# A change to a kernel

A Trainium2 kernel in raw Bass for eight cores. Each change is traced through the code before it is run; then its result is given, and at the end why.

## The inputs

From the reference program:

~~~python
D_MODEL = 2048
BATCH = 16
SEQ = 2048
DEPTH = 2
WIDTH_POOL = D_MODEL // 4
WIDTH_CONV = (3 * D_MODEL) // 8
WIDTH_SGU = D_MODEL - WIDTH_POOL - WIDTH_CONV
POOL_WINDOWS = (2, 4, 8, 16)
N_POOL_GROUPS = len(POOL_WINDOWS)
POOL_GROUP_DIM = WIDTH_POOL // N_POOL_GROUPS
CONV_WIDTH = 31
N_SGU_HEADS = 6
SGU_HEAD_DIM = WIDTH_SGU // N_SGU_HEADS
CHUNK = 128
D_FF = 4 * D_MODEL
IN_WIDTH = WIDTH_POOL + 2 * WIDTH_CONV + 2 * WIDTH_SGU
N_MOD = 6
LN_EPS = 1e-5
ALPHA = (2.0 * DEPTH) ** 0.25
BETA = (8.0 * DEPTH) ** -0.25
MOD_INIT = 0.5
kernel_name = 'hybrid_pool_conv_sgu_deepnorm_block'
def setup_inputs(seed: int = 0) -> dict:
    key = jax.random.key(seed)
    ks = jax.random.split(key, 24)
    f32 = jnp.float32
    nrm = lambda k, shape, s: jax.random.normal(k, shape, f32) * s
    L, D = DEPTH, D_MODEL
    return {
        'x': nrm(ks[0], (BATCH, SEQ, D), 1.0),
        'c': nrm(ks[1], (BATCH, D), 1.0),
        'w_mod': nrm(ks[2], (L, D, N_MOD * D), MOD_INIT * D ** -0.5),
        'b_mod': nrm(ks[3], (L, N_MOD * D), 0.02),
        'w_in': nrm(ks[4], (L, D, IN_WIDTH), D ** -0.5),
        'w_pool': nrm(ks[5], (L, N_POOL_GROUPS, POOL_GROUP_DIM, POOL_GROUP_DIM), POOL_GROUP_DIM ** -0.5),
        'ls_pool': 1.0 + nrm(ks[6], (L, WIDTH_POOL), 0.02),
        'conv_w': nrm(ks[7], (L, CONV_WIDTH, WIDTH_CONV), CONV_WIDTH ** -0.5),
        'conv_b': nrm(ks[8], (L, WIDTH_CONV), 0.02),
        'ln_conv_g': 1.0 + nrm(ks[9], (L, WIDTH_CONV), 0.02),
        'ln_conv_b': nrm(ks[10], (L, WIDTH_CONV), 0.02),
        'w_sgu': nrm(ks[11], (L, N_SGU_HEADS, CHUNK, CHUNK), CHUNK ** -0.5),
        'b_sgu': 1.0 + nrm(ks[12], (L, N_SGU_HEADS, CHUNK), 0.02),
        'ln_sgu_g': 1.0 + nrm(ks[13], (L, WIDTH_SGU), 0.02),
        'ln_sgu_b': nrm(ks[14], (L, WIDTH_SGU), 0.02),
        'w_out': nrm(ks[15], (L, D, D), BETA * D ** -0.5),
        'ln_mix_g': 1.0 + nrm(ks[16], (L, D), 0.02),
        'ln_mix_b': nrm(ks[17], (L, D), 0.02),
        'w_ff1': nrm(ks[18], (L, D, D_FF), D ** -0.5),
        'w_ff2': nrm(ks[19], (L, D_FF, D), BETA * D_FF ** -0.5),
        'ln_ff_g': 1.0 + nrm(ks[20], (L, D), 0.02),
        'ln_ff_b': nrm(ks[21], (L, D), 0.02),
    }
~~~

## The kernel

This version passes the check below. Parts that the changes do not touch are left out, as marked.

~~~python
import numpy as np
import concourse.bass as bass
import concourse.mybir as mybir
from concourse.bass_utils import run_bass_kernel_spmd
from contextlib import ExitStack
F32 = mybir.dt.float32
BF16 = mybir.dt.bfloat16
U8 = mybir.dt.uint8
I32 = mybir.dt.int32
AF = mybir.ActivationFunctionType
ALU = mybir.AluOpType
D = 2048
KC = 16
T = 512
L_ALL = 2
SEQ = 2048
UE = 4096
ZE = 4096
CE = 2560
KE = 2048
NCV = 12
PIECE = 2048
NPIECE = 8
ALPHA = (2.0 * L_ALL) ** 0.25
EPS = 1e-5
EPSM = EPS / (ALPHA * ALPHA)
NCORES = 8
NGC = 192
NMU = NGC // 2
U_A, U_GV, U_ZU, U_OUT, U_F1, U_F2 = 0, 2, 8, 11, 19, 51
NU = 83
NSU = 56
NPASS = 4
NHX = 4
COL = {1: 0, 2: 1, 5: 2, 6: 3, 7: 4, 3: 5, 4: 6}
PPN = (("lncg", 6), ("lncb", 6), ("lnsg", 6), ("lnsb", 6), ("ls", 4),
       ("lnmg", 16), ("lnmb", 16), ("lnfg", 16), ("lnfb", 16), ("cb", 48))
NPP = L_ALL * sum(n for _, n in PPN)
HALO = 4
HW = 64 + HALO
SHM, S1M, GMA, SHF, S1F, GFA = range(6)
NBANK = 6
SUMB, SQB = 6, 7
class Sem:
    def __init__(self, h):
        self.h, self.n = h, 0
class Events:
    def __init__(self, old):
        self.old, self.new = old, {}
    def up(self, sem, by, *names):
        sem.n += by
        for name in names:
            assert name not in self.new, name
            self.new[name] = (sem.h, sem.n)
        return sem.h, by
    def at(self, name):
        if self.old is None:
            return None
        return self.old[name]
class Engine:
    def __init__(self, e, ev):
        self.e, self.ev, self.seen = e, ev, {}
    def wait_ge(self, name):
        got = self.ev.at(name)
        if got is not None and self.seen.get(got[0].name, 0) < got[1]:
            self.e.wait_ge(got[0], got[1])
            self.seen[got[0].name] = got[1]
class Plan:
    def __init__(self, npair):
        self.npair = npair
        self.raw = []
        self.units = []
        self.begin, self.end = {}, {}
        self.rr = 0
        self.uses = [0] * NBANK
        self.turns = {}
        self.f = 0
        self.ln = 0
        self.held = {}
    def bank(self):
        i = self.rr % NBANK
        self.rr += 1
        self.uses[i] += 1
        return i, self.uses[i]
    def turn(self, buf, *names):
        was = self.turns.get(buf, ())
        self.turns[buf] = names
        return was
    def unit(self, kind, g, store=False):
        i = len(self.units)
        self.units.append((kind, g, store))
        self.begin.setdefault(len(self.raw), []).append(i)
        return i
    def done(self, i, *names):
        self.end.setdefault(len(self.raw), []).append((i, names))
    def add(self, *step):
        self.raw.append(step)
    def steps(self):
        out, live, last = [], {}, {}
        freed, fetched, stored = {}, {}, set()
        self.place = {}
        issued = 0
        def fill():
            nonlocal issued
            while issued < len(self.units):
                kind, g, keep = self.units[issued]
                size = 1 if kind == "s" else 4
                busy = {p for i in live for p in self.place[i]}
                spots = [p for p in range(0, NPIECE, size) if not busy & set(range(p, p + size))]
                if not spots:
                    return
                lo = min(spots, key=lambda p: max(last.get(p + d, -1) for d in range(size)))
                cnt = fetched.get((kind, g), 0)
                fetched[(kind, g)] = cnt + 1
                how, store = "load", False
                if kind in ("m", "f"):
                    how = "cast"
                elif kind in ("w", "z"):
                    late = kind == "z" or g % NU < U_F1
                    how = "cast" if cnt <= late else "load"
                    store = how == "cast" and cnt == late
                if store:
                    stored.add(issued)
                self.place[issued] = tuple(range(lo, lo + size))
                was = sorted({w for p in self.place[issued] for w in freed.get(p, ())}, key=str)
                out.append(("unit", issued, kind, g, lo, how, store, was))
                for p in self.place[issued]:
                    last[p] = issued
                live[issued] = True
                issued += 1
        for n, step in enumerate(self.raw):
            for i in self.begin.get(n, ()):
                fill()
                assert issued > i, (i, issued, step)
            out.append(step)
            for i, names in self.end.get(n, ()):
                live.pop(i)
                for p in self.place[i]:
                    freed[p] = tuple(names) + ((("stored", i),) if i in stored else ())
                fill()
        assert issued == len(self.units)
        return out
class Bg:
    def __init__(self, items, s0, s1):
        self.items, self.s0, self.s1, self.done = items, s0, s1, 0
    def pump(self, i):
        want = len(self.items) * (i + 1 - self.s0) / float(self.s1 - self.s0)
        while self.done < len(self.items) and self.done < want:
            self.items[self.done]()
            self.done += 1
    def flush(self):
        while self.done < len(self.items):
            self.items[self.done]()
            self.done += 1
def make_plan(npair):
    P = Plan(npair)
    NP_ = L_ALL * npair
    def mod(u):
        i = P.unit("m", u)
        P.done(i, ("mod_pe", u))
        P.add("mod", u, i, P.bank())
    def stat(n, sub, b, oc, pos):
        si = pos % 2
        sqt = (si, P.turn(("sq", si), ("acq", n, sub, b, pos))) if pos > 0 else None
        prev = P.first.get(b)
        if pos == 0:
            P.first[b] = oc
        P.add("stat", n, sub, b, oc, pos, prev, sqt)
    P.first = {}
    def stats():
        i = P.ln
        P.ln += 1
        return i, P.turn("stat", ("ln_last", i)), P.turn(("t", 0), ("recip", i))
    def main_ln(n, sub, b, extra):
        idx = []
        def begin():
            idx.append(stats())
        items = [lambda: None, lambda: (begin(), P.add("sa", n, sub, b, idx[0])),
                 lambda: P.add("sb", idx[0], float(D), 1), lambda: None, lambda: P.add("sc", idx[0][0])]
        for kc in range(KC):
            items.append(lambda kc=kc: P.add("norm", n, sub, b, kc, idx[0][0]))
            if extra[kc] is not None:
                items.append(extra[kc])
        return items
    def ln_mix(n, b):
        return main_ln(n, 0, b, [lambda kc=kc: P.add("h", n, 1, b, kc) for kc in range(KC)])
    def ln_ff(n, b):
        extra = [None] * KC
        for q in range(4):
            extra[q * 4 + 3] = lambda q=q: P.add("park", n, b, q)
        return main_ln(n, 1, b, extra)
    def hstream(n):
        def ld(i):
            P.add("hld", n, i, P.turn(("hx", i % NHX), ("h", n, 0, i // KC, i % KC)))
        def use(i):
            P.add("huse", n, i)
            if i + NHX < 2 * KC:
                ld(i + NHX)
        return [lambda: [ld(i) for i in range(NHX)]] + [lambda i=i: use(i) for i in range(2 * KC)]
    def plain_ff(n):
        return n % npair == 0
    def pair(n):
        l, p = n // npair, n % npair
        first = p == 0
        plain = plain_ff(n)
        ticks, att, bgs = [], {}, []
        def at(t, fn):
            att.setdefault(t, []).append(fn)
        def held(key, kind, g, begin):
            if begin:
                P.held[key] = P.unit(kind, g)
            return P.held[key]
        def gate(b, c):
            i = held("in", "w", l * NU + U_GV + c, b == 0)
            P.add("gate", n, b, c, i, P.bank(), P.turn(("ft", b), ("val", n, b, c)))
        def val(b, c):
            i = P.held["in"]
            if b == 1:
                P.done(i, ("val_pe", n, 1, c))
            P.add("val", n, b, c, i, P.bank(), P.turn(("hp", b), ("hs", n, b, c)))
        def cload(u):
            P.add("cload", n, u, "cast" if p < 2 else "load", p == 1)
        def conv(u):
            P.add("conv", n, u, P.bank(), P.turn(("co", u % 2), ("cs", n, u)))
            for v in (u + 1,) if u < 3 else (4, 5) if u == 3 else (u + 2,):
                if v < NCV:
                    cload(v)
        def csq(b, c):
            P.add("csq", n, b, c, P.turn(("hp", c % 2), ("cstat", n, b, c)))
        cln = {}
        def cstats(b, c):
            if c == 0:
                cln[b] = stats()
            P.add("cstat", n, b, c, cln[b])
        def conv_ln(b):
            def two(c):
                for k in (c, c + 1):
                    P.add("cnorm", n, b, k, cln[b][0], P.turn(("at", k % 2), ("silu", n, b, k)))
                for k in (c, c + 1):
                    P.add("silu", n, b, k)
            return [lambda: P.add("sb", cln[b], 768.0, 0), lambda: None, lambda: P.add("sc", cln[b][0])] + [
                lambda c=c: two(c) for c in range(0, 6, 2)]
        def pool(b, g):
            i = held("in", "w", l * NU + U_A + g // 2, g % 2 == 0 and b == 0)
            if g % 2 == 1 and b == 1:
                P.done(i, ("a_pe", n, b, g))
            P.add("a", n, b, g, i, P.bank(), P.turn(("at", b), ("pooled", n, b, g), ("ahalo", n, b, g)),
                  P.turn(("ft", 0), ("pooled", n, b, g)), P.turn(("ft", 1), ("pooled", n, b, g)))
        def zv(b, tb, i3):
            i = held("z", "z", l * 3 + i3, b == 0 and tb == 0)
            if b == 1 and tb == 3:
                P.done(i, ("zv_pe", n, b, tb, i3))
            P.add("zv", n, b, tb, i3, i, P.bank())
        def zu(b, h):
            i = held("in", "w", l * NU + U_ZU + h // 2, h % 2 == 0 and b == 0)
            if h % 2 == 1 and b == 1:
                P.done(i, ("zu_pe", n, b, h))
            P.add("zu", n, b, h, i, P.bank())
        def out(b, oc, begin, end):
            i = held("out", "w", l * NU + U_OUT + oc // 2, begin)
            if end:
                P.done(i, ("out_pe", n, b, oc))
            bank = P.bank()
            P.add("out", n, b, oc, i, bank)
            P.add("resid", n, 0, b, oc, bank, 0, True)
            stat(n, 0, b, oc, oc)
        def ff1(b, q, i, half, unit, names):
            j = half * 8 + i
            f = P.f % 2
            P.f += 1
            if names:
                P.done(unit, ("ff1_pe", n, q, b, j), *names[1:])
            P.add("ff1", n, q, b, j, half, unit, P.bank(), f, P.turn(("ft", f), ("f", n, q, b, j)))
        def ff2(b, q, i, half, unit, names):
            oc = half * 8 + i
            if names:
                P.done(unit, ("ff2_pe", n, q, b, oc), *names[1:])
            bank = P.bank()
            P.add("ff2", n, q, b, oc, half, unit, bank)
            P.add("resid", n, 1, b, oc, bank, q, q == NPASS - 1)
            if q == NPASS - 1:
                stat(n, 1, b, oc, 2 * i + half)
        def prep(su, unit):
            P.add("prep", l, su, unit, su % 2, P.turn(("st", su % 2), ("sstored", l, su)))
        def ff1_plain(q):
            def tick(i, b, half, begin, end):
                g = l * NU + U_F1 + q * 8 + i
                kind = "w" if q == 0 else "f"
                unit = held("ff", kind, g, begin)
                su = (q - 1) * 8 + i
                ff1(b, q, i, half, unit, end and ((0,) if q == 0 else (0, ("astored", l, su), ("prep", l, su))))
                if begin and q > 0:
                    prep(su, unit)
                if q == 0 and not plain and b == 1 and half == 1:
                    P.add("fcomb", n, q, i)
# ... lines 296 to 304 left out
        def ff2_plain(q):
            def tick(i, k):
                b, half = k % 2, k // 2
                g = l * NU + U_F2 + q * 8 + i
                su = 24 + q * 8 + i
                unit = held("ff", "f", g, k == 0)
                ff2(b, q, i, half, unit, (0, ("astored", l, su), ("prep", l, su)) if k == 3 else None)
                if k == 0:
                    prep(su, unit)
            for i in range(8):
                for k in range(4):
                    ticks.append(lambda i=i, k=k: tick(i, k))
        class Block:
            def __init__(self, typ, q, i):
                self.typ, self.q, self.i = typ, q, i
                self.su = (q - 1) * 8 + i if typ == 1 else 24 + q * 8 + i
                self.key = (n, typ, q, i)
# ... lines 322 to 353 left out
        def chain(blocks):
            order = []
            for k, blk in enumerate(blocks):
                order += [(blk, 2), (blk, 5)]
                if k:
                    order += [(blocks[k - 1], 7), (blocks[k - 1], 6)]
                order += [(blk, 1), (blk, 4), (blk, 3)]
            order += [(blocks[-1], 7), (blocks[-1], 6)]
            for blk, m in order:
                ticks.append(lambda blk=blk, m=m: blk.product(m))
# ... lines 364 to 370 left out
            at(4 * c + 10, lambda c=c: conv(2 * c + 1))
            for b in range(2):
                at(4 * c + 12, lambda b=b, c=c: P.add("ycload", n, b, c))
        at(4, lambda: cload(0))
        at(31, lambda: P.add("hgsave", n))
        for g in range(4):
            for b in range(2):
# ... lines 378 to 414 left out
        else:
# ... lines 416 to 418 left out
            bgs.append(Bg([lambda k=k: P.add("hcomb2", n, k) for k in range(8)], 132, 164))
            for q in range(NPASS):
                last = len(ticks)
                chain([Block(2, q, i) for i in range(8)]
                      + [Block(1, q + 1, i) for i in range(8) if q + 1 < NPASS])
        if n < NP_ - 1:
            bgs.append(Bg(hstream(n + 1), last + 1, len(ticks) - 2))
# ... lines 426 to 428 left out
        mods = lambda us: [lambda u=u: mod(u) for u in us]
# ... lines 430 to 432 left out
            bgs.append(Bg(mods(range(40, 48)), 108, 158))
        elif l == 0:
            a, z = 48 + 48 * (p - 1) // (npair - 1), 48 + 48 * p // (npair - 1)
            bgs.append(Bg(mods(range(a, z)), 4, 66))
        at(10, lambda: P.add("consts", l, n, P.bank(), P.bank()))
        P.add("constload", l, n)
        P.add("hghalo", n)
        for i, f in enumerate(ticks):
            f()
            for a in att.get(i, ()):
                a()
# ... lines 444 to 447 left out
            b_.flush()
        assert max(att) < len(ticks)
    P.nt = P.nr = 0
    P.add("setup")
    for b in range(2):
        for q in range(4):
            P.add("xload", 0, b, q)
# ... lines 455 to 466 left out
def build_program(npair):
    P = make_plan(npair)
    steps = P.steps()
    old = None
    for _ in range(2):
        nc, old = emit(npair, P, steps, old)
    return nc
def emit(npair, P, steps, old):
    nc = bass.Bass("TRN2", target_bir_lowering=False, dynamic_dma_scratch_size=4096)
    ntile = 2 * npair
    def dram(name, shape, dt, kind):
        return nc.dram_tensor(name, shape, dt, kind=kind).ap()
# ... lines 479 to 495 left out
    ev = Events(old)
    es = ExitStack()
    with es:
        def sem(name):
            return Sem(es.enter_context(nc.semaphore(name)))
        pe, act, dve, pool, sp = (Engine(e, ev) for e in (nc.tensor, nc.scalar, nc.vector, nc.gpsimd, nc.sync))
        pe_done, act_done, dve_done, pool_done = (sem(f"{x}_done") for x in ("pe", "act", "dve", "pool"))
        consts_in = [sem(f"consts_in{i}") for i in range(3)]
        unit_hw = [sem(f"unit_hw{i}") for i in range(NPIECE)]
        unit_sw = [sem(f"unit_sw{i}") for i in range(NPIECE)]
        stored = [sem(f"stored{i}") for i in range(NPIECE)]
        const_in = sem("const_in")
        conv_hw = [sem(f"conv_hw{i}") for i in range(2)]
        conv_sw = [sem(f"conv_sw{i}") for i in range(2)]
        conv_kept = [sem(f"conv_kept{i}") for i in range(2)]
        sum_out = [sem(f"sum_out{i}") for i in range(2)]
        a_out = [sem(f"a_out{i}") for i in range(2)]
        x_in = [sem(f"x_in{i}") for i in range(8)]
        hx_in = [sem(f"hx_in{i}") for i in range(NHX)]
        parked = [sem(f"parked{i}") for i in range(8)]
# ... lines 516 to 519 left out
        ARENA = 225088
        arena = es.enter_context(nc.sbuf_tensor("arena", [128, ARENA], U8))[:, :]
        psum = es.enter_context(nc.psum_tensor("ps", [128, 8 * 512], F32))[:, :]
        banks = [psum[:, i * 512:(i + 1) * 512] for i in range(8)]
        cur = [0]
        def alloc(nbytes):
            lo = (cur[0] + 63) // 64 * 64
            cur[0] = lo + nbytes
            assert cur[0] <= ARENA, cur[0]
            return lo
        def view(lo, dt, n):
            return arena[:, lo:lo + n * (4 if dt in (F32, I32) else 2)].bitcast(dt)
        XO = [alloc(32768) for _ in range(2)]
        HO = [alloc(16384) for _ in range(2)]
        HX0 = alloc(24576)
        F0 = alloc(57344)
# ... lines 536 to 538 left out
        YO = [alloc(16384) for _ in range(2)]
        HGO = [alloc(48 * HW * 2) for _ in range(2)]
        assert HGO[1] - HGO[0] == 48 * HW * 2
        VGO = [alloc(1024) for _ in range(2)]
        ATO = [alloc(528 * 4) for _ in range(2)]
        HPO = [alloc(1024) for _ in range(2)]
        COO = [alloc(1024) for _ in range(2)]
        assert cur[0] <= end_f
        cur[0] = end_f
        VLO = [HX0, HX0 + 6144]
        WKO = HX0 + 12288
        RG = alloc(NPIECE * PIECE)
        sq = [view(alloc(2048), F32, 512) for _ in range(2)]
        ACO = alloc(8192)
        acc = [view(ACO, F32, 512), view(ACO + 4096, F32, 512)]
        acq = [view(ACO + 2048, F32, 512), view(ACO + 6144, F32, 512)]
        rbuf = [view(ACO + 2048 * i, F32, 512) for i in range(4)]
        CVO = [ACO - 2048, ACO - 2048 + 5120]
        tb_ = [view(alloc(2048), F32, 512) for _ in range(2)]
        tmpa = tb_[0]
        ft = [view(alloc(528 * 4), F32, 528) for _ in range(2)]
# ... lines 560 to 583 left out
        fT = [view(F0 + b * 16384, BF16, KC * T).rearrange("p (k t) -> p k t", t=T) for b in range(2)]
        hX = [view(HX0 + m * 8192, BF16, 8 * T).rearrange("p (k t) -> p k t", t=T) for m in range(3)]
        fX = [view(FX0 + m * 8192, BF16, 8 * T).rearrange("p (k t) -> p k t", t=T) for m in range(3)]
        hx_in_buf = [view(HX0 + i * 2048, F32, T) for i in range(NHX)]
        cvw = [view(o, BF16, CE) for o in CVO]
        sums = [view(FX0 + i * 10240, BF16, 5120).rearrange("p (m t) -> p m t", t=1024) for i in range(2)]
        hg = view(HGO[0], BF16, 2 * 48 * HW).rearrange("p (b g t) -> p b g t", b=2, t=HW)
        vln = [view(o, BF16, 4 * 768).rearrange("p (b f) -> p b f", f=768) for o in VLO]
# ... lines 592 to 595 left out
        for nm, cnt in PPN:
            ppo[nm] = (o, cnt)
            o += L_ALL * cnt
        def ppv(nm, l, i0=0, cnt=1):
            o_, per = ppo[nm]
            return pp[:, o_ + l * per + i0:o_ + l * per + i0 + cnt]
        def dsc(m, l, kc, b):
            a = ((l * 6 + m) * 16 + kc) * 2 + b
            return der[:, a:a + 1]
        def mod_at(m, l, kc):
            return ("mod", l * 48 + m * 8 + kc // 2)
        def slot(i, dt, lo, cnt):
            return view(RG + P.place[i][0] * PIECE + lo, dt, cnt)
        def cbuf(u):
            return 0 if u < 4 else u % 2
        def ff1_last(n):
            return ("ff1_pe", n, NPASS - 1, 1, 15) if n % npair == 0 else ("prod", 6, n, 1, NPASS - 1, 7)
        def ff2_last(n):
            return ("ff2_pe", n, NPASS - 1, 1, 15) if n % npair == 0 else ("prod", 6, n, 2, NPASS - 1, 7)
        def operand(m, plain, extra, k):
            if m in (1, 6, 7):
                return extra[(1, 6, 7).index(m)][:, k, :]
            return plain[{2: 0, 5: 1, 4: 0, 3: 1}[m]][:, k + (8 if m in (5, 4) else 0), :]
        def cell(what, i):
            return {"11": (0, i), "12": (1, i), "21": (0, i + 8), "22": (1, i + 8)}[what]
        def vg(b, tb, i3):
            return view((YO[b] + 10240 + tb * 1024, HGO[b] + tb * 1024, VGO[b])[i3], F32, 256)
        def x_rows(n, b):
            return (b * npair + n % npair) * 128
        def pe_program():
            e = pe.e
            def take(bank):
                if bank[1] > 1:
                    pe.wait_ge(("free", bank[0], bank[1] - 1))
                return banks[bank[0]]
# ... lines 631 to 792 left out
        def act_program():
            e = act.e
            def h_op(n, sub, b, kc, src):
                l = n // npair
                msc, msh = ((S1M, SHM), (S1F, SHF))[sub]
                act.wait_ge(mod_at(msc, l, kc))
                act.wait_ge(mod_at(msh, l, kc))
                if sub == 1:
                    act.wait_ge(("zu_pe", n, b, 5))
                elif n > 0:
                    act.wait_ge(ff1_last(n - 1))
                names = [("h", n, sub, b, kc)]
                e.activation(out=hT[b][:, kc, :], in_=src, func=AF.Identity, scale=dsc(msc, l, kc, b),
                             bias=dsc(msh, l, kc, b)).then_inc(*ev.up(act_done, 1, *names))
            for s in steps:
# ... lines 808 to 900 left out
                elif k == "zfin":
                    _, n, b, tb = s
                    sm = small[b * 4 + tb]
                    act.wait_ge(("vshift", n, b, tb))
                    for i3 in range(3):
                        act.wait_ge(("zv", n, b, tb, i3))
                        names = [("zfin", n, b, tb)] if i3 == 2 else []
                        e.activation(out=vln[b][:, tb, i3 * 256:(i3 + 1) * 256], in_=vg(b, tb, i3), func=AF.Identity,
# ... lines 909 to 915 left out
                elif k == "stat":
                    _, n, sub, b, oc, pos, prev, sqt = s
                    act.wait_ge(("xf", n, sub, b, oc))
                    if pos == 0:
                        if n > 0 or sub > 0:
                            act.wait_ge(("sa", n, 0, b) if sub else ("sa", n - 1, 1, b))
                        e.activation(out=acq[b], in_=xT[b][:, oc, :], func=AF.Square).then_inc(
                            *ev.up(act_done, 1, ("sq", n, sub, b, 0)))
# ... lines 924 to 961 left out
        def dve_program():
            e = dve.e
            def ins(i, *names):
                i.then_inc(*ev.up(dve_done, 1, *names))
            for s in steps:
# ... lines 967 to 1103 left out
                elif k == "sgu":
# ... lines 1105 to 1117 left out
                    e.tensor_tensor(out=yT[b][:, 10 + h, :], in0=ft[b][:, 0:T], in1=yT[b][:, 10 + h, :],
                                    op=ALU.mult).then_inc(*ev.up(dve_done, 1, ("sgu", n, b, h)))
                elif k == "resid":
                    _, n, sub, b, oc, bank, q, final = s
# ... lines 1122 to 1135 left out
                        *ev.up(dve_done, 1, ("free", *bank), *names))
                elif k == "hcomb":
                    _, n, kk = s
                    for b in range(2):
                        dve.wait_ge(("h", n, 1, b, kk))
                        dve.wait_ge(("h", n, 1, b, kk + 8))
                    ins(e.tensor_tensor(out=hX[0][:, kk, :], in0=hT[0][:, kk, :], in1=hT[1][:, kk + 8, :], op=ALU.add))
# ... lines 1143 to 1239 left out
                elif k == "ff1":
# ... lines 1241 to 1243 left out
                    e.scalar_tensor_tensor(out=fT[b][:, j, :], in0=banks[bank[0]], scalar=0.0, in1=ft[f][:, 0:T],
                                           op0=ALU.is_gt, op1=ALU.mult).then_inc(
                        *ev.up(dve_done, 1, ("f", n, q, b, j), ("free", *bank)))
        def load(q, eng, s):
            _, i, kind, g, lo, how, store, was = s
            for w in was:
                q.wait_ge(w)
            if kind == "s":
                l, su, m = g
                rows = slice((l * NSU + su) * 128, (l * NSU + su + 1) * 128)
                q.wait_ge(("astored" if m in (3, 4) else "sstored", l, su))
                eng.dma_start(out=slot(i, BF16, 0, 1024),
                              in_=ws_d[rows, COL[m] * 1024:(COL[m] + 1) * 1024]).then_inc(
# ... lines 1257 to 1260 left out
            if how == "cast":
                eng.dma_start(out=slot(i, BF16, 0, UE), in_=f_d[rows, :], max_dma_last_dim=8192).then_inc(
                    *ev.up(unit_sw[lo], 16, ("unit", i)))
            else:
                q.wait_ge(("copy", kind, g))
                eng.dma_start(out=slot(i, BF16, 0, UE), in_=b_d[rows, :]).then_inc(
                    *ev.up(unit_hw[lo], 16, ("unit", i)))
        def conv_load(q, eng, n, u, how):
            l, i = n // npair, cbuf(u)
            if u in (0, 5) and n > 0:
                q.wait_ge(("sa", n - 1, 1, 0 if u == 0 else 1))
                q.wait_ge(("acq", n - 1, 1, 1, KC - 1))
            if u > 0 and u != 5:
                v = u - 1 if u < 5 else u - 2
                q.wait_ge(("conv_pe", n, v))
                if n % npair == 1:
                    q.wait_ge(("ckept", l, v))
            rows = slice((l * NCV + u) * 128, (l * NCV + u + 1) * 128)
            if how == "cast":
                eng.dma_start(out=cvw[i], in_=wcv_d[rows, :], max_dma_last_dim=8192).then_inc(
                    *ev.up(conv_sw[i], 16, ("cunit", n, u)))
            else:
                q.wait_ge(("ckept", l, u))
                eng.dma_start(out=cvw[i], in_=wcvb_d[rows, :]).then_inc(*ev.up(conv_hw[i], 16, ("cunit", n, u)))
        def pool_program():
            e = pool.e
            for s in steps:
# ... lines 1288 to 1295 left out
                elif k == "consts":
                    _, l, n, *two = s
                    w3 = wsm.rearrange("p (a t) -> p a t", t=128)
                    pool.wait_ge(("constload", n))
                    e.affine_select(out=w3, in_=w3, pattern=[[0, 6], [1, 128]], compare_op=ALU.is_ge, fill=0.0,
                                    base=0, channel_multiplier=-1).then_inc(*ev.up(pool_done, 1, ("wsm", n)))
                    pool.wait_ge(("wsm", n))
                    e.tensor_copy(out=wmt.rearrange("p a t -> p (a t)"), in_=wsm).then_inc(
                        *ev.up(pool_done, 1, ("wmt", n)))
                    e.tensor_copy(out=wpb.rearrange("p a t -> p (a t)"), in_=wpf).then_inc(
                        *ev.up(pool_done, 1, ("wpb", n)))
                elif k == "hghalo":
                    _, n = s
                    if n > 0:
                        pool.wait_ge(ff2_last(n - 1))
                        if (n - 1) % npair == 0:
                            pool.wait_ge(("sstored", (n - 1) // npair, NSU - 1))
                            pool.wait_ge(("sstored", (n - 1) // npair, NSU - 2))
                        if n % npair:
                            pool.wait_ge(("hgsave", n - 1))
                    for b in range(2):
                        if n % npair == 0:
# ... lines 1318 to 1321 left out
                elif k == "hgsave":
                    _, n = s
                    pool.wait_ge(("hghalo", n, 1))
                    for b in range(2):
                        for c in range(6):
                            pool.wait_ge(("hgload", n, b, c))
                        names = [("hgsave", n)] if b == 1 else []
                        e.tensor_copy(out=hhalo[:, b], in_=hg[:, b, :, HW - HALO:HW]).then_inc(
                            *ev.up(pool_done, 1, *names))
                elif k == "a":
                    _, n, b, g, i, bank, was, _, _ = s
                    for w in was:
                        pool.wait_ge(w)
                    if n % npair == 0:
                        m = e.memset(aT[b][:, 0:16], 0.0)
                    else:
                        pool.wait_ge(("ahalo", n - 1, b, g))
                        m = e.tensor_copy(out=aT[b][:, 0:16], in_=ahalo[:, b, g])
                    m.then_inc(*ev.up(pool_done, 1, ("athalo", n, b, g)))
# ... lines 1341 to 1367 left out
        def sp_program():
            e = sp.e
            for s in steps:
# ... lines 1371 to 1375 left out
                elif k == "unit":
# ... lines 1377 to 1379 left out
                    elif store:
                        b_d = {"w": wb_d, "z": wzb_d}[kind]
                        sp.wait_ge(("unit", i))
                        e.dma_start(out=b_d[g * 128:(g + 1) * 128, :], in_=slot(i, BF16, 0, UE)).then_inc(
                            *ev.up(stored[lo], 16, ("stored", i), ("copy", kind, g)))
                elif k == "cload":
# ... lines 1386 to 1388 left out
                    elif store:
                        r0 = (n // npair * NCV + u) * 128
                        sp.wait_ge(("cunit", n, u))
                        e.dma_start(out=wcvb_d[r0:r0 + 128, :], in_=cvw[cbuf(u)]).then_inc(
                            *ev.up(conv_kept[cbuf(u)], 16, ("ckept", n // npair, u)))
                elif k == "constload":
                    _, l, n = s
                    if n > 0:
                        sp.wait_ge(("h", n, 0, 1, KC - 1))
                    e.dma_start(out=view(WKO, F32, KE), in_=wk_d[l * 128:(l + 1) * 128, :]).then_inc(
                        *ev.up(const_in, 16, ("constload", n)))
                elif k == "prep":
                    _, l, su, i, st, was = s
                    r0 = (l * NSU + su) * 128
                    sp.wait_ge(("unit", i))
                    for m, at in ((3, 0), (4, 6144)):
                        names = [("astored", l, su)] if m == 4 else []
                        e.dma_start(out=ws_d[r0:r0 + 128, COL[m] * 1024:(COL[m] + 1) * 1024],
                                    in_=slot(i, BF16, at, 1024)).then_inc(*ev.up(a_out[st], 16, *names))
                    sp.wait_ge(("prep", l, su))
                    e.dma_start(out=ws_d[r0:r0 + 128, 0:5120], in_=sums[st].rearrange("p m t -> p (m t)")).then_inc(
                        *ev.up(sum_out[st], 16, ("sstored", l, su)))
                elif k == "xload":
                    _, n, b, q = s
                    r0 = x_rows(n, b)
                    if n > 0:
                        sp.wait_ge(("park", n - 1, b, q))
                    if n >= npair:
                        sp.wait_ge(("park", n - npair, b, q))
                    src = x_d if n < npair else xp_d
                    e.dma_start(out=view(XO[b] + q * 8192, F32, 2048),
                                in_=src[r0:r0 + 128, q * 2048:(q + 1) * 2048]).then_inc(
                        *ev.up(x_in[b * 4 + q], 16, ("xload", n, b, q)))
                elif k == "hld":
                    _, n, i, was = s
                    b, kc = i // KC, i % KC
                    r0 = x_rows(n, b)
                    sp.wait_ge(ff1_last(n - 1))
                    for w in was:
                        sp.wait_ge(w)
                    if n >= npair:
                        sp.wait_ge(("park", n - npair, b, kc // 4))
                    src = x_d if n < npair else xp_d
                    e.dma_start(out=hx_in_buf[i % NHX], in_=src[r0:r0 + 128, kc * T:(kc + 1) * T]).then_inc(
                        *ev.up(hx_in[i % NHX], 16, ("hld", n, i)))
                elif k == "val":
                    _, n, b, c, i, bank, _ = s
                    r0 = (b * 6 + c) * 128
                    sp.wait_ge(("val", n, b, c))
                    if n > 0:
                        sp.wait_ge(("hgload", n - 1, b, c))
                    e.dma_start(out=hs_d[r0:r0 + 128, :].rearrange("(p c) (g s) -> (c g) p s", p=8, g=8),
                                in_=hp[b].rearrange("q (p s) -> q p s", s=64)).then_inc(
                        *ev.up(hs_out[b], 16, ("hs", n, b, c)))
                elif k == "hgload":
                    _, n, b, c = s
                    r0 = (b * 6 + c) * 128
                    sp.wait_ge(("hs", n, b, c))
                    e.dma_start(out=hg[:, b, c * 8:c * 8 + 8, HALO:HW],
                                in_=hs_d[r0:r0 + 128, :].rearrange("q (g s) -> q g s", s=64)).then_inc(
                        *ev.up(hg_in[b * 6 + c], 16, ("hgload", n, b, c)))
                elif k == "conv":
                    _, n, u, bank, _ = s
                    c = u // 2
                    sp.wait_ge(("conv", n, u))
                    if n > 0:
                        sp.wait_ge(("ycload", n - 1, 0, c))
                        sp.wait_ge(("ycload", n - 1, 1, c))
                    e.dma_start(out=cs_d[c * 128:(c + 1) * 128, (u % 2) * 512:(u % 2 + 1) * 512],
# ... lines 1458 to 1472 left out
def _chunk_a(W, col):
    return W[:, col:col + 128].reshape(16, 128, 128).transpose(1, 0, 2).reshape(128, 2048)
# ... lines 1475 to 1516 left out
    def pch(a, n):
        return f(a).reshape(L_ALL, n, 128).transpose(2, 0, 1).reshape(128, -1)
# ... lines 1519 to 1523 left out
    wk = np.concatenate([np.concatenate([f(inp["w_sgu"])[l].transpose(2, 0, 1).reshape(128, 768),
                                         f(inp["w_pool"])[l].transpose(1, 0, 2).reshape(128, 512),
                                         np.broadcast_to(f(inp["b_sgu"])[l].reshape(1, 768), (128, 768))], axis=1)
                         for l in range(L_ALL)], axis=0)
    return dict(wsl=wsl, wz=wz, wcv=wcv, wk=np.ascontiguousarray(wk), wmod=wmod, bmod=bmod, pp=pp), cT
def _tile(x):
    B, S_, D_ = x.shape
    return np.ascontiguousarray(x.reshape(B, S_ // T, T, KC, 128).transpose(0, 1, 4, 3, 2).reshape(-1, KC * T))
def _untile(y, S_):
    return y.reshape(-1, S_ // T, 128, KC, T).transpose(0, 1, 4, 3, 2).reshape(-1, S_, D)
def _maps(inputs, ncores):
    x = np.asarray(inputs["x"], dtype=np.float32)
    sh, cT = _prep_shared(inputs)
    maps = []
    for r in range(ncores):
        m = dict(sh)
        m["x"] = _tile(x[2 * r:2 * r + 2])
        m["c2"] = np.ascontiguousarray(cT[:, :, 2 * r:2 * r + 2].reshape(128, 32))
        maps.append(m)
    return maps
def kernel(**inputs):
    B, S_, D_ = inputs["x"].shape
    maps = _maps(inputs, NCORES)
    nc = build_program(S_ // T)
    res = run_bass_kernel_spmd(nc, maps, core_ids=list(range(NCORES)))
    return np.concatenate([_untile(np.asarray(res.results[r]["y"], dtype=np.float32), S_)
                           for r in range(NCORES)], axis=0)
~~~

## The check

Each version is built for the chip and then run in the instruction-level simulator with its race detector on. The run must end, and the outputs must be finite and agree with the reference within bounds. A version can fail by a data race, a semaphore race, a deadlock, NaN or inf, wrong values, a read of memory that it has not written, or a refusal by the build. The simulator fills memory that was never written with NaN and refuses most reads of bytes that still belong to an earlier tile.

## Change 1, to the kernel above

~~~diff
--- before.py
+++ after.py
@@ -21,6 +21,7 @@
 NCV = 12
 PIECE = 2048
 NPIECE = 8
+SPARE = {"v": (8,), "c": (12,), "k": (16,), "f": (20, 24, 28, 32, 36, 40)}
 ALPHA = (2.0 * L_ALL) ** 0.25
 EPS = 1e-5
 EPSM = EPS / (ALPHA * ALPHA)
@@ -77,6 +78,13 @@
         self.f = 0
         self.ln = 0
         self.held = {}
+        self.windows, self.shut = [], {}
+    def lend(self, part, *names):
+        self.windows.append([part, len(self.raw), names, None, None])
+    def take_back(self, part, key):
+        w = [w for w in self.windows if w[0] == part][-1]
+        w[3:] = [len(self.raw), key]
+        self.shut.setdefault(key, [])
     def bank(self):
         i = self.rr % NBANK
         self.rr += 1
@@ -96,10 +104,12 @@
     def add(self, *step):
         self.raw.append(step)
     def steps(self):
-        out, live, last = [], {}, {}
-        freed, fetched, stored = {}, {}, set()
+        out, live, last, gone = [], {}, {}, {}
+        freed, fetched, stored, lent = {}, {}, set(), {}
         self.place = {}
         issued = 0
+        now = 0
+        end_at = {i: n for n, got in self.end.items() for i, _ in got}
         def fill():
             nonlocal issued
             while issued < len(self.units):
@@ -107,16 +117,30 @@
                 size = 1 if kind == "s" else 4
                 busy = {p for i in live for p in self.place[i]}
                 spots = [p for p in range(0, NPIECE, size) if not busy & set(range(p, p + size))]
+                home = {}
+                if size == 4:
+                    for w in self.windows:
+                        if w[1] <= now and end_at[issued] < w[3]:
+                            for p in SPARE[w[0]]:
+                                if p not in busy:
+                                    spots.append(p)
+                                    home[p] = w
                 if not spots:
                     return
                 lo = min(spots, key=lambda p: max(last.get(p + d, -1) for d in range(size)))
+                if lo in home:
+                    w = home[lo]
+                    if lent.get(lo) is not w:
+                        lent[lo] = w
+                        freed[lo] = w[2]
+                    self.shut[w[4]].append(issued)
                 cnt = fetched.get((kind, g), 0)
                 fetched[(kind, g)] = cnt + 1
                 how, store = "load", False
                 if kind in ("m", "f"):
                     how = "cast"
                 elif kind in ("w", "z"):
-                    late = kind == "z" or g % NU < U_F1
+                    late = (kind == "z" or g % NU < U_F1) and g < (3 if kind == "z" else NU)
                     how = "cast" if cnt <= late else "load"
                     store = how == "cast" and cnt == late
                 if store:
@@ -128,7 +152,11 @@
                     last[p] = issued
                 live[issued] = True
                 issued += 1
+        opens = {w[1] for w in self.windows}
         for n, step in enumerate(self.raw):
+            now = n
+            if n in opens:
+                fill()
             for i in self.begin.get(n, ()):
                 fill()
                 assert issued > i, (i, issued, step)
@@ -137,8 +165,10 @@
                 live.pop(i)
                 for p in self.place[i]:
                     freed[p] = tuple(names) + ((("stored", i),) if i in stored else ())
+                gone[i] = freed[self.place[i][0]]
                 fill()
         assert issued == len(self.units)
+        self.shut = {key: sorted({w for i in got for w in gone[i]}, key=str) for key, got in self.shut.items()}
         return out
 class Bg:
     def __init__(self, items, s0, s1):
@@ -219,12 +249,12 @@
                 P.done(i, ("val_pe", n, 1, c))
             P.add("val", n, b, c, i, P.bank(), P.turn(("hp", b), ("hs", n, b, c)))
         def cload(u):
-            P.add("cload", n, u, "cast" if p < 2 else "load", p == 1)
+            keep = 1 if l == 0 else 0
+            P.add("cload", n, u, "cast" if p <= keep else "load", p == keep)
         def conv(u):
             P.add("conv", n, u, P.bank(), P.turn(("co", u % 2), ("cs", n, u)))
-            for v in (u + 1,) if u < 3 else (4, 5) if u == 3 else (u + 2,):
-                if v < NCV:
-                    cload(v)
+            if u + 2 < NCV:
+                cload(u + 2)
         def csq(b, c):
             P.add("csq", n, b, c, P.turn(("hp", c % 2), ("cstat", n, b, c)))
         cln = {}
@@ -371,7 +401,7 @@
             at(4 * c + 10, lambda c=c: conv(2 * c + 1))
             for b in range(2):
                 at(4 * c + 12, lambda b=b, c=c: P.add("ycload", n, b, c))
-        at(4, lambda: cload(0))
+        at(2, lambda: [cload(0), cload(1)])
         at(31, lambda: P.add("hgsave", n))
         for g in range(4):
             for b in range(2):
@@ -419,6 +449,7 @@
             bgs.append(Bg([lambda k=k: P.add("hcomb2", n, k) for k in range(8)], 132, 164))
             for q in range(NPASS):
                 last = len(ticks)
+                ff1_end = ("prod", 6, n, 1, NPASS - 1, 7)
                 chain([Block(2, q, i) for i in range(8)]
                       + [Block(1, q + 1, i) for i in range(8) if q + 1 < NPASS])
         if n < NP_ - 1:
@@ -433,10 +464,25 @@
             bgs.append(Bg(mods(range(40, 48)), 108, 158))
         elif l == 0:
             a, z = 48 + 48 * (p - 1) // (npair - 1), 48 + 48 * p // (npair - 1)
-            bgs.append(Bg(mods(range(a, z)), 4, 66))
+            bgs.append(Bg(mods(range(a, a + 8)), 2, 36))
+            bgs.append(Bg(mods(range(a + 8, z)), 70, 112))
         at(10, lambda: P.add("consts", l, n, P.bank(), P.bank()))
+        if n == 0:
+            P.take_back("c", ("cv0", 0))
+            P.take_back("k", ("wk", 0))
+            P.take_back("f", ("hg", 0))
+        elif n % npair == 1:
+            P.take_back("c", ("cv0", n))
         P.add("constload", l, n)
         P.add("hghalo", n)
+        at(45, lambda: P.take_back("v", ("vln", n)))
+        at(69, lambda: [P.lend(part, ("sgu", n, 0, 5), ("sgu", n, 1, 5)) for part in "vck"])
+        if not plain:
+            at(115, lambda: [P.take_back(part, ("hx", n)) for part in "vck"])
+            if n < NP_ - 1:
+                at(last, lambda: P.lend("v", ff1_end))
+        else:
+            at(last, lambda: P.take_back("k", ("hst", n + 1)))
         for i, f in enumerate(ticks):
             f()
             for a in att.get(i, ()):
@@ -448,6 +494,8 @@
             b_.flush()
         assert max(att) < len(ticks)
     P.nt = P.nr = 0
+    for part in "vckf":
+        P.lend(part)
     P.add("setup")
     for b in range(2):
         for q in range(4):
@@ -501,15 +549,16 @@
         pe, act, dve, pool, sp = (Engine(e, ev) for e in (nc.tensor, nc.scalar, nc.vector, nc.gpsimd, nc.sync))
         pe_done, act_done, dve_done, pool_done = (sem(f"{x}_done") for x in ("pe", "act", "dve", "pool"))
         consts_in = [sem(f"consts_in{i}") for i in range(3)]
-        unit_hw = [sem(f"unit_hw{i}") for i in range(NPIECE)]
-        unit_sw = [sem(f"unit_sw{i}") for i in range(NPIECE)]
-        stored = [sem(f"stored{i}") for i in range(NPIECE)]
+        spare = [p for part in SPARE.values() for p in part]
+        unit_hw = {i: sem(f"unit_hw{i}") for i in [*range(NPIECE), *spare]}
+        unit_sw = {i: sem(f"unit_sw{i}") for i in [0, 4, *spare]}
+        stored = {i: sem(f"stored{i}") for i in [0, 4, *spare]}
         const_in = sem("const_in")
         conv_hw = [sem(f"conv_hw{i}") for i in range(2)]
         conv_sw = [sem(f"conv_sw{i}") for i in range(2)]
         conv_kept = [sem(f"conv_kept{i}") for i in range(2)]
         sum_out = [sem(f"sum_out{i}") for i in range(2)]
-        a_out = [sem(f"a_out{i}") for i in range(2)]
+        a_out = [sem(f"a_out{i}") for i in range(8)]
         x_in = [sem(f"x_in{i}") for i in range(8)]
         hx_in = [sem(f"hx_in{i}") for i in range(NHX)]
         parked = [sem(f"parked{i}") for i in range(8)]
@@ -546,14 +595,14 @@
         assert cur[0] <= end_f
         cur[0] = end_f
         VLO = [HX0, HX0 + 6144]
-        WKO = HX0 + 12288
+        WKO = HX0 + 13312
         RG = alloc(NPIECE * PIECE)
         sq = [view(alloc(2048), F32, 512) for _ in range(2)]
         ACO = alloc(8192)
         acc = [view(ACO, F32, 512), view(ACO + 4096, F32, 512)]
         acq = [view(ACO + 2048, F32, 512), view(ACO + 6144, F32, 512)]
         rbuf = [view(ACO + 2048 * i, F32, 512) for i in range(4)]
-        CVO = [ACO - 2048, ACO - 2048 + 5120]
+        CVO = [HX0 + 8192, ACO - 2048]
         tb_ = [view(alloc(2048), F32, 512) for _ in range(2)]
         tmpa = tb_[0]
         ft = [view(alloc(528 * 4), F32, 528) for _ in range(2)]
@@ -584,7 +633,7 @@
         fT = [view(F0 + b * 16384, BF16, KC * T).rearrange("p (k t) -> p k t", t=T) for b in range(2)]
         hX = [view(HX0 + m * 8192, BF16, 8 * T).rearrange("p (k t) -> p k t", t=T) for m in range(3)]
         fX = [view(FX0 + m * 8192, BF16, 8 * T).rearrange("p (k t) -> p k t", t=T) for m in range(3)]
-        hx_in_buf = [view(HX0 + i * 2048, F32, T) for i in range(NHX)]
+        hx_in_buf = [view(HX0 + 16384 + i * 2048, F32, T) for i in range(NHX)]
         cvw = [view(o, BF16, CE) for o in CVO]
         sums = [view(FX0 + i * 10240, BF16, 5120).rearrange("p (m t) -> p m t", t=1024) for i in range(2)]
         hg = view(HGO[0], BF16, 2 * 48 * HW).rearrange("p (b g t) -> p b g t", b=2, t=HW)
@@ -604,10 +653,12 @@
             return der[:, a:a + 1]
         def mod_at(m, l, kc):
             return ("mod", l * 48 + m * 8 + kc // 2)
+        def home(p):
+            return RG + p * PIECE if p < NPIECE else HX0 + (p - 8) * PIECE if p < 20 else F0 + (p - 20) * PIECE
         def slot(i, dt, lo, cnt):
-            return view(RG + P.place[i][0] * PIECE + lo, dt, cnt)
+            return view(home(P.place[i][0]) + lo, dt, cnt)
         def cbuf(u):
-            return 0 if u < 4 else u % 2
+            return u % 2
         def ff1_last(n):
             return ("ff1_pe", n, NPASS - 1, 1, 15) if n % npair == 0 else ("prod", 6, n, 1, NPASS - 1, 7)
         def ff2_last(n):
@@ -902,6 +953,11 @@
                     _, n, b, tb = s
                     sm = small[b * 4 + tb]
                     act.wait_ge(("vshift", n, b, tb))
+                    act.wait_ge(("conv_pe", n, NCV - 2))
+                    for w in P.shut[("vln", n)]:
+                        act.wait_ge(w)
+                    if n in (1, npair):
+                        act.wait_ge(("ckept", n // npair, NCV - 2))
                     for i3 in range(3):
                         act.wait_ge(("zv", n, b, tb, i3))
                         names = [("zfin", n, b, tb)] if i3 == 2 else []
@@ -1136,6 +1192,8 @@
                         *ev.up(dve_done, 1, ("free", *bank), *names))
                 elif k == "hcomb":
                     _, n, kk = s
+                    for w in P.shut[("hx", n)]:
+                        dve.wait_ge(w)
                     for b in range(2):
                         dve.wait_ge(("h", n, 1, b, kk))
                         dve.wait_ge(("h", n, 1, b, kk + 8))
@@ -1267,13 +1325,18 @@
                     *ev.up(unit_hw[lo], 16, ("unit", i)))
         def conv_load(q, eng, n, u, how):
             l, i = n // npair, cbuf(u)
-            if u in (0, 5) and n > 0:
-                q.wait_ge(("sa", n - 1, 1, 0 if u == 0 else 1))
+            if u == 0:
+                if n > 0:
+                    q.wait_ge(ff1_last(n - 1))
+                for w in P.shut.get(("cv0", n), ()):
+                    q.wait_ge(w)
+            if u == 1 and n > 0:
+                q.wait_ge(("sa", n - 1, 1, 0))
                 q.wait_ge(("acq", n - 1, 1, 1, KC - 1))
-            if u > 0 and u != 5:
-                v = u - 1 if u < 5 else u - 2
+            if u > 1:
+                v = u - 2
                 q.wait_ge(("conv_pe", n, v))
-                if n % npair == 1:
+                if n in (1, npair):
                     q.wait_ge(("ckept", l, v))
             rows = slice((l * NCV + u) * 128, (l * NCV + u + 1) * 128)
             if how == "cast":
@@ -1306,6 +1369,8 @@
                         *ev.up(pool_done, 1, ("wpb", n)))
                 elif k == "hghalo":
                     _, n = s
+                    for w in P.shut.get(("hg", n), ()):
+                        pool.wait_ge(w)
                     if n > 0:
                         pool.wait_ge(ff2_last(n - 1))
                         if (n - 1) % npair == 0:
@@ -1395,6 +1460,8 @@
                     _, l, n = s
                     if n > 0:
                         sp.wait_ge(("h", n, 0, 1, KC - 1))
+                    for w in P.shut.get(("wk", n), []) + P.shut.get(("cv0", n), []):
+                        sp.wait_ge(w)
                     e.dma_start(out=view(WKO, F32, KE), in_=wk_d[l * 128:(l + 1) * 128, :]).then_inc(
                         *ev.up(const_in, 16, ("constload", n)))
                 elif k == "prep":
@@ -1404,7 +1471,7 @@
                     for m, at in ((3, 0), (4, 6144)):
                         names = [("astored", l, su)] if m == 4 else []
                         e.dma_start(out=ws_d[r0:r0 + 128, COL[m] * 1024:(COL[m] + 1) * 1024],
-                                    in_=slot(i, BF16, at, 1024)).then_inc(*ev.up(a_out[st], 16, *names))
+                                    in_=slot(i, BF16, at, 1024)).then_inc(*ev.up(a_out[su % 8], 16, *names))
                     sp.wait_ge(("prep", l, su))
                     e.dma_start(out=ws_d[r0:r0 + 128, 0:5120], in_=sums[st].rearrange("p m t -> p (m t)")).then_inc(
                         *ev.up(sum_out[st], 16, ("sstored", l, su)))
@@ -1424,6 +1491,8 @@
                     b, kc = i // KC, i % KC
                     r0 = x_rows(n, b)
                     sp.wait_ge(ff1_last(n - 1))
+                    for w in P.shut.get(("hst", n), ()):
+                        sp.wait_ge(w)
                     for w in was:
                         sp.wait_ge(w)
                     if n >= npair:
~~~

### Trace

1. Hunks in order.
   - `SPARE` adds 8 KiB unit slots: 8, 12, 16 in HX0 and 20..40 in F0.
   - `lend`/`take_back` record windows. `fill` may place size-4 units there, and `shut` gathers their release events.
   - `late` is cut to layer 0. `cload` keeps at p = 1 for l = 0 and at p = 0 for l = 1. Weights alternate over two buffers, and the first two are loaded at tick 2.
   - The layer-1 `mod` work is split over ticks 2–36 and 70–112. Windows open and close inside `pair`.
   - Semaphores become dicts, and `a_out` grows to 8.
   - WKO, both `CVO` buffers and `hx_in_buf` move. `home` maps slots to bytes.
   - Waits are added in zfin, hcomb, conv_load, hghalo, constload and hld.

2. HX0 map in bytes. Slot 8 is 0..8192, slot 12 is 8192..16384, slot 16 is 16384..24576. `vln` is 0..12288. `CVO[0]` is 8192..13312 (CE = 2560 bf16 = 5120 B). WKO is 13312..21504 (2048 fp32). `hx_in_buf` is 16384..24576. `hX[0..2]` fills all 24576. The largest F slot ends at (40-20)*2048+8192 = 49152, inside 57344. All bounds hold.

3. Does a window still open carry `None` into `end_at[issued] < w[3]`? With npair = 4 there are eight pairs. The initial v closes at tick 45 of pair 0; c, k and f close before its constload. At tick 69 v, c and k reopen. A non-plain pair closes them at 115, reopens v at `last` unless n = 7, and closes it at tick 45 of the next pair. Plain pairs 0 and 4 close k at `last`, c at the start of pairs 1 and 5, and v at tick 45 of those pairs. Every window gets an end.

4. Can a lent unit outlive its window? `P.done` stamps the index of the step about to be added, and the test is strictly below the take-back index. The last reader therefore precedes the closing. `gone[i]` includes `("stored", i)`, so a store still reading a slot is also awaited. On a fresh window `freed[lo] = w[2]` imposes the lender's events; the other three pieces carry at most stale, already met names.

5. Slot semaphores: size-4 units start at 0, 4 or a spare. `unit_sw` and `stored` have those keys, and `unit_hw` also covers pieces 1..7 for size-1 loads. A slot is refilled only after its reader, which waited on the previous count, so two loads do not share a count in flight. About 21 semaphores are added, and the printed lists leave room.

6. zfin against `CVO[0]`: `vln` overlaps 8192..12288. The added `act.wait_ge(("conv_pe", n, NCV - 2))` covers u = 10, the last even unit. The keeping store reads that buffer in n = 1 and n = 4, exactly `n in (1, npair)`, where ckept of u = 10 is awaited. `P.shut[("vln", n)]` covers slot 8. The overlap with slot 12 is protected because c is taken back before pair 0's first conv load, before pair 1's and 5's, and at 115 otherwise.

7. Conv loads. u = 0 waits `ff1_last(n - 1)` (last `hX` reader) and the `cv0` releases. u = 1 takes ACO-2048..ACO+3072, the range of the old `CVO[0]`, under the same two waits: sa of b = 0 and the last acq. `acc[1]`, at ACO+4096, is no longer touched, so the removed u = 5 wait has nothing left to protect. u = 2 waits conv_pe 0, and u = 11 waits conv_pe 9, each the former user of that buffer.

8. Keep logic. In l = 0, p = 0 casts, p = 1 casts and stores, p = 2 loads. In l = 1, p = 0 casts and stores, p = 1 loads behind ckept. For `w` units g >= NU, and for `z` units g >= 3, makes `late` false, so count 0 casts and stores and count 1 waits `("copy", kind, g)`. No load lacks a writer.

9. Is the store of u = 11 finished before `acq[0]` overwrites part of `CVO[1]` in the out phase? For u <= 9 `conv_load` waits ckept of the former user, but for u = 11 the printed `stat` lines wait only `xf` and `sa`. The base kernel had the same need for units 10 and 11 in pairs 1 and 5, so any wait must lie in left-out lines. The store moves from pair 5 to pair 4; whether such a wait is conditioned on `n % npair == 1` is not printed. This remains a possible race, not a demonstrated one.

10. hld and constload. `hx_in_buf` now lies in `hX[2]`, and `ff1_last(n - 1)` orders it. After a plain pair the `hst` wait frees slot 16. constload waits `("h", n, 0, 1, KC - 1)`, the last hx reader, and its bytes 13312..16384 in slot 12 are covered by the cv0 waits for n = 0, 1, 5.

11. Lending at 69 names `sgu` of head 5 for both b. Those DVE events follow the PE reads of `vln`, the bias reads from WKO, the Pool copies feeding those reads, and (through zfin) the ckept of u = 10. At 115 hcomb waits the closing events before writing `hX[0]`. v is lent again behind `ff1_end`, the final reader of that operand. Each direction has an edge.

12. F0 in pair 0: Pool waits the shut events at hghalo before its halo writes and later `aT` memsets. zv results come from PE products issued after the borrowed `mod` products, and MATMULs complete in program order according to the Trainium skill's tensor-engine page. Those evacuations therefore follow the borrowed reads.

13. Could moving u = 1 to tick 2 hang a queue? Its load waits the previous pair's sa, which PE reaches early in the next pair. Some Bg ranges are left out, so a cycle is neither shown nor ruled out. The new waits name steps earlier in the plan, which favours progress.

14. `a_out[su % 8]` spreads two +16 increments per su, and `astored` is named on the second only, so its value needs both. A reuse eight units later lies behind the slot release, which for ff units waits `astored`.

15. Forecast: the riskiest printed access is zfin writing `vln` over `CVO[0]` and slot 8, closed by conv_pe of NCV-2, the ckept wait and the vln list. Step 9 is the main residual risk, a data race in pair 4, resting on lines not printed. The printed lines point to a pass.

Verdict before the run: it passes the check (chance of passing: 64 in 100).

### Result

The version passed the check. It also gave the right result on a Trainium2 chip.

## Why change 1 passed

A near version failed with a data race:

~~~text
RaceCondition: Single-core race (core 0)
WRITE(arena) without proper synchronization with prior op READ(arena) which is PE instruction #31843, but this WRITE is only synchronized with PE instructions through #31822. The current op is SDMA packets on HWDGE queue of SP (qSPDynamicHW) engines 0,1,2,3,4,5,6,7,8,9,10,11,12,13,14,15 (#2211 on engine 0).
Prior Instruction I-36262 :  PE Matmult out=[dt.float32@ps_set+2560:[[4096, 128], [1, 512]]] in=[dt.bfloat16@arena_set+71680:[[112544, 128], [1, 512]], dt.bfloat16@arena_set+55808:[[112544, 128], [1, 128]]] start_tensor_calc=False stop_tensor_calc=False tile_size=(128, 128) tile_position=(0, 0) 
[cut]
~~~

From that version to this one:

~~~diff
--- before.py
+++ after.py
@@ -402,5 +402,4 @@
             for b in range(2):
                 at(4 * c + 12, lambda b=b, c=c: P.add("ycload", n, b, c))
-        at(2, lambda: P.take_back("c", ("cv0", n)) if n % npair == 1 else None)
         at(2, lambda: [cload(0), cload(1)])
         at(31, lambda: P.add("hgsave", n))
@@ -473,4 +472,6 @@
             P.take_back("k", ("wk", 0))
             P.take_back("f", ("hg", 0))
+        elif n % npair == 1:
+            P.take_back("c", ("cv0", n))
         P.add("constload", l, n)
         P.add("hghalo", n)
@@ -1460,7 +1461,6 @@
                     if n > 0:
                         sp.wait_ge(("h", n, 0, 1, KC - 1))
-                    else:
-                        for w in P.shut[("wk", 0)] + P.shut[("cv0", 0)]:
-                            sp.wait_ge(w)
+                    for w in P.shut.get(("wk", n), []) + P.shut.get(("cv0", n), []):
+                        sp.wait_ge(w)
                     e.dma_start(out=view(WKO, F32, KE), in_=wk_d[l * 128:(l + 1) * 128, :]).then_inc(
                         *ev.up(const_in, 16, ("constload", n)))
~~~

The easiest break was the constants load over a lent slot. `WKO = HX0 + 13312` spans HX0+13312..21504, while slot 12 spans HX0+8192..16384. A plain pair lends part `c` at tick 69 and keeps it lent through its ff2 phase.

The message ties to this. The allocations give HX0 = 98304. The Matmult's 128-wide operand at bf16 element 55808 starts at byte 111616 = HX0+13312, the first byte of WKO and offset 5120 of slot 12. Its 512-wide operand, at byte 143360, is where `fT[1][:, 4, :]` lies. A read not ordered before a write that waits for `ff1_last(n - 1)` comes after it, so this is an ff2 product. The writer is a DMA on SP's queue. The message does not print its destination, but `constload` is the only step whose own waits differ between the two versions, and its destination starts at this byte, where `CVO[0]` ends.

In the near version `c` was taken back at tick 2, after `P.add("constload", l, n)`, and constload waited for `shut` only when n = 0. For pairs 1 and 5 it had just `("h", n, 0, 1, KC - 1)`, which puts the load behind `ff1_last(n - 1)` but not behind every later ff2 read: PE is ordered through #31822, and the read is #31843, 21 later. Here `P.take_back("c", ("cv0", n))` comes first and constload waits `P.shut.get(("cv0", n), [])`. The rule comes from the code and message: a write over lent bytes must wait for the borrower's last read.

The trace in hindsight. The forecast was right. Step 10 decided it: "its bytes 13312..16384 in slot 12 are covered by the cv0 waits for n = 0, 1, 5" names, for n = 1 and 5, exactly what the near version lacked; it had the wait for n = 0. One detail is false: step 11 calls `ff1_end`, which is product 6, the final reader of `hX[0]`, but `operand` gives `extra[0]` to product 1 and `extra[1]` to product 6. `chain` issues product 6 of a block after its product 1, so the edge still holds. Recounted: 9 + 3 + 3 + 6 = 21 added semaphores, and 49152 as the end of the last F slot.

Step 15 ranked zfin as riskiest, while the near run broke at constload.

Step 9 (whether the u = 11 store precedes the `acq[0]` write) and step 13 rested on left-out lines. Step 12's "borrowed `mod` products" also assumes what the left-out opening holds. The passing run reported no race or hang on these three points.

To carry over. When a buffer is lent to in-flight weight units, list every later writer whose byte range overlaps the lent slot, and check that the window closes before each writer in the plan and that each writer, DMA loads included, waits for the borrowers' release events.
